# A change to a kernel

A Trainium2 kernel in raw Bass. Each change is traced through the code before it is run; then its result is given, and at the end why.

## The inputs

From the reference program:

~~~python
D_MODEL = 1024
BATCH = 1
SEQ = 2048
DEPTH = 1
D_MIX = D_MODEL
HG_HEADS = 4
HG_DK = 128
HG_DV = 128
HG_WIDTH = HG_HEADS * HG_DV
HG_CHUNK = 64
AT_HEADS = 8
AT_HEAD_DIM = 64
AT_WIDTH = AT_HEADS * AT_HEAD_DIM
DILATED_PATTERNS = ((128, 1), (512, 4), (2048, 16))
ATT_BLOCK = 128
ROPE_THETA = 10000.0
NORM_EPS = 1e-6
IN_SPLITS = (HG_HEADS * HG_DK, HG_HEADS * HG_DK, HG_WIDTH, HG_WIDTH,
             AT_WIDTH, AT_WIDTH, AT_WIDTH, AT_WIDTH)
IN_COLS = sum(IN_SPLITS)
kernel_name = "hgrn2_dilated_attn_parallel_hybrid"
_drawn_inputs = setup_inputs
def setup_inputs(seed: int = 0) -> dict:
    key = jax.random.key(seed)
    ks = jax.random.split(key, 8)
    x = jax.random.normal(ks[0], (BATCH, SEQ, D_MODEL), jnp.float32)
    norm_w = 1.0 + 0.02 * jax.random.normal(ks[1], (DEPTH, D_MODEL), jnp.float32)
    w_in = jax.random.normal(ks[2], (DEPTH, D_MODEL, IN_COLS), jnp.float32) * D_MODEL ** -0.5
    hgrn_lb_logits = 0.5 * jax.random.normal(ks[3], (DEPTH + 1, HG_HEADS * HG_DK), jnp.float32)
    hg_norm_w = 1.0 + 0.02 * jax.random.normal(ks[4], (DEPTH, HG_HEADS * HG_DV), jnp.float32)
    w_out = jax.random.normal(ks[5], (DEPTH, D_MIX, D_MODEL), jnp.float32) * D_MIX ** -0.5
    final_norm_w = 1.0 + 0.02 * jax.random.normal(ks[6], (D_MODEL,), jnp.float32)
    return {"x": x, "norm_w": norm_w, "w_in": w_in, "hgrn_lb_logits": hgrn_lb_logits,
            "hg_norm_w": hg_norm_w, "w_out": w_out, "final_norm_w": final_norm_w}
def setup_inputs(seed=0):
    import zlib
    import numpy as np
    out = dict(_drawn_inputs(seed))
    spreads = {}
    factors = {'norm_w': 4.613, 'hgrn_lb_logits': 2.71, 'hg_norm_w': 7.514, 'final_norm_w': 2.738}
    for name, (base, spread) in spreads.items():
        noise = np.random.default_rng([zlib.crc32(name.encode()), seed]).standard_normal(out[name].shape)
        drawn = base * np.exp(spread * noise) if base else spread * noise
        out[name] = __import__('jax').numpy.asarray(drawn.astype(out[name].dtype))
    for name, factor in factors.items():
        out[name] = (out[name] * factor).astype(out[name].dtype)
    return out
~~~

## The kernel

This version passes the check below. Parts that the changes do not touch are left out, as marked.

~~~python
import itertools
from contextlib import ExitStack
import numpy as np
import concourse.bass as bass
from concourse import mybir
F32 = mybir.dt.float32
F32R = mybir.dt.float32r
I32 = mybir.dt.int32
ALU = mybir.AluOpType
ACT = mybir.ActivationFunctionType
P = 128
SEQ, D = 2048, 1024
KT_N = D // P
TILES = SEQ // P
HG_UNITS, AT_UNITS = 4, 4
DENSE = HG_UNITS
AT_BLOCKS = AT_UNITS * 4
AT_TILES = AT_UNITS * 16
HG_PIECES = 4 * (2 * HG_UNITS + 3)
GC = 256
PIECES = 4
X_SLOTS = 4
Q_SLOTS = 3
NEAR_SLOTS = 3
FAR_SLOTS = 6
AT_SLOTS = 3
MX_SLOTS = 4
BLOCKS = 4
BT = SEQ // BLOCKS
CH = BT // P
HD = 64
EPS = 1e-6
PARTS = 8
# ... lines 34 to 51 stand in the diff
        if n + 1 < AT_BLOCKS:
            groups += [("A", n + 1), ("B", n + 1)]
        groups.append(("Z", n))
    return [(kind, n, part) for kind, n in groups for part in range(PARTS)]
def filler_bank(kind, n):
    if n == 0 and kind != "Z":
        return 0 if kind == "A" else 7
    index = 3 * n + {"A": -1, "B": 0, "Z": 4}[kind]
# ... lines 60 to 64 left out
def far_runs(tile):
    runs, kk, many = [], 0, tile // CH % BLOCKS + 1
    while kk < many:
        run = min(many - kk, FAR_SLOTS - far_slot(tile, kk) % FAR_SLOTS)
# ... lines 69 to 72 left out
    return sum(len(far_runs(z)) for z in range(tile % 2, tile + 1, 2))
def build(nc, x, w_groups, w_units, w_out, norm_w, gate_g, lb_logits, final_w, rope, near_mask, far_mask, tri_masks, out):
    vg_dram = nc.dram_tensor("values_gates", (HG_UNITS, SEQ, GC), F32, kind="Internal").ap()
    v_dram = nc.dram_tensor("values", (2, SEQ, GC), F32, kind="Internal").ap()
    mixed_dram = nc.dram_tensor("mixed", (SEQ, D // 2), F32, kind="Internal").ap()
# ... lines 78 to 80 left out
    with ExitStack() as ctx:
# ... lines 82 to 84 left out
        def sem(name):
            return ctx.enter_context(nc.semaphore(name))
        bank = [ctx.enter_context(nc.psum_tensor(f"bank{i}", [P, 512], F32)) for i in range(8)]
        U_HI, U_LO, W_AT, STAGE, IDENT, SG, VG, ROOM_AT, NW = 0, 16384, 32768, 40960, 41984, 42112, 42368, 42880, 57040
        ROOM = NW - ROOM_AT
        u_hi = at("u_hi", U_HI, [KT_N, SEQ], F32R)
        u_lo = at("u_lo", U_LO, [KT_N, SEQ], F32R)
        w_hi = [at(f"w_hi{s}", W_AT + 4096 * s, [KT_N, GC], F32R) for s in range(2)]
        w_lo = [at(f"w_lo{s}", W_AT + 4096 * s + 2048, [KT_N, GC], F32R) for s in range(2)]
        stage = [at(f"stage{s}", STAGE + 512 * s, [2, GC]) for s in range(2)]
        ident = at("ident", IDENT, [P])
# ... lines 96 to 114 left out
        lb_all, omlb_all = r.take(HG_UNITS), r.take(HG_UNITS)
        lb, omlb = r.take(1), r.take(1)
        lb_in, lb_tmp = r.take(2, HG_UNITS), r.take(HG_UNITS)
        half_neg = r.take(16)
        g_all = r.take(HG_UNITS + 1, P)
        g_cur = r.take(P)
        qb, kb, fb, Ab, Rb, Vb = (r.take(BT) for _ in range(6))
        sgq, osq = r.take(BT), r.take(BT)
        base_k, base_q, lev8, lev16, lev32, lev64 = (r.take(BT) for _ in range(6))
        q_in = r.take(BT)
        st = r.take(CH, P)
        k_tok = r.take(CH, P)
        states = [r.take(CH, P) for _ in range(2)]
        tot = {h: r.take(BT // h) for h in (8, 16, 32, 64, 128)}
        vg_blk = [r.take(CH, GC) for _ in range(2)]
        ms_o, rs_o = r.take(CH), r.take(CH)
# ... lines 131 to 155 left out
        r1, _ = take("r1", [BT])
        t2, t2_at = take("t2", [BT])
        t3, _ = take("t3", [BT])
# ... lines 159 to 161 left out
        far_v, _ = take("far_v", [FAR_SLOTS, P])
        near_v, _ = take("near_v", [NEAR_SLOTS, P])
        p_far, _ = take("p_far", [2, BT])
        far_m, _ = take("far_m", [BT])
        gate, _ = take("gate", [BT])
# ... lines 167 to 170 left out
        w16, _ = take("w16", [2, 2, CH])
# ... lines 172 to 201 left out
        lo_done, vz_ready, sig_done = sem("lo_done"), sem("vz_ready"), sem("sig_done")
        gate_done, gated, vg_stored0 = sem("gate_done"), sem("gated"), sem("vg_stored0")
        vg_stored1, q_ready, f_ready = sem("vg_stored1"), sem("q_ready"), sem("f_ready")
        sq_done, f_read, q_read = sem("sq_done"), sem("f_read"), sem("q_read")
        fk_ready, lev_ready, lev_mm = sem("fk_ready"), sem("lev_ready"), sem("lev_mm")
        lev_read, kt_mm, kt_read = sem("lev_read"), sem("kt_mm"), sem("kt_read")
        u_mm, st_ready, o_mm = sem("u_mm"), sem("st_ready"), sem("o_mm")
        osq_done, rs_done, out_done0 = sem("osq_done"), sem("rs_done"), sem("out_done0")
# ... lines 210 to 215 stand in the diff
        z_done, roped, qk_hi = sem("z_done"), sem("roped"), sem("qk_hi")
        qk_lo, ks_landed, tab_landed = sem("qk_lo"), sem("ks_landed"), sem("tab_landed")
# ... lines 218 to 239 left out
        vg_stored = [vg_stored0, vg_stored1]
        vg_loaded = [vg_loaded0, vg_loaded1]
        out_stored = [out_stored0, out_stored1]
        fill = filler_parts()
        AHEAD = 12
# ... lines 245 to 268 left out
        def vz_bank(t, beside):
            return {"prologue": (bank[7], bank[0]), "hgrn": (bank[7], bank[4]), "dense": (bank[1], bank[2])}[beside][t % 2]
# ... lines 271 to 276 left out
        def _(sp):
            def after(semaphore, value):
                sp.wait_ge(semaphore, value)
                if not isinstance(value, int):
                    sp.sem_inc(passed_sp, 1)
            def load_piece(n, i):
                if not (isinstance(n, int) and 4 * n + i < 2):
                    after(lo_done, n * 4 + (i - 1))
                sp.dma_start(stage[i % 2][:, :, :],
                             w_groups[bass.ds(n, 1), :, 2 * i:2 * i + 2, :].rearrange("a p k c -> (a p) k c"))\
                    .then_inc(w_landed[i % 2], 16)
            def phase1_store(U, t, values=False):
                if values:
                    after(sig_done, U * 16 + (t + 1))
                    sp.dma_start(v_dram[U - HG_UNITS, t * P:(t + 1) * P, :], vg_tile[t % 2][:, :]).then_inc(vg_stored[t % 2], 16)
                    return
                after(gated, U * 16 + (t + 1))
                sp.dma_start(vg_dram[bass.ds(U, 1), t * P:(t + 1) * P, :].rearrange("a t c -> (a t) c"),
                             vg_tile[t % 2][:, :]).then_inc(vg_stored[t % 2], 16)
# ... lines 296 to 305 left out
            sp.dma_start(lb_in, lb_logits).then_inc(lb_landed, 16)
            sp.dma_start(g_all, gate_g).then_inc(g_landed, 16)
            load_x(2)
            load_piece(0, 2)
            load_x(3)
            load_piece(0, 3)
            sp.dma_start(tri, tri_masks).then_inc(tri_landed, 16)
# ... lines 313 to 357 stand in the diff
                sp.dma_start(xr[t % MX_SLOTS][:, :], x[t * P:(t + 1) * P, :]).then_inc(xr_landed[t % MX_SLOTS], 16)
            def load_attended(t):
                sp.dma_start(at_in[t % AT_SLOTS][:, :, :],
                             at_dram.rearrange("(k p) s -> p k s", k=4)[:, :, t * P:(t + 1) * P]).then_inc(at_landed[t % AT_SLOTS], 16)
            def store_output(n):
                v, b = divmod(n, BLOCKS)
                sp.dma_start(at_dram[v * P:(v + 1) * P, b * BT:(b + 1) * BT], wide[:, 0, :]).then_inc(comb_stored, 16)
# ... lines 365 to 370 left out
            def load_near(T):
                v, t = divmod(T, TILES)
                src = v_dram[v // 2, t * P:(t + 1) * P, (v % 2) * P:(v % 2 + 1) * P]
# ... lines 374 to 514 left out
            for t in range(TILES - MX_SLOTS, TILES):
                after(fin_done, t + 1)
                sp.dma_start(out[t * P:(t + 1) * P, :], hh[t % 2][:, :]).then_inc(fin_stored[t % 2], 16)
            after(fin_stored[0], TILES // 2 * 16)
# ... lines 519 to 542 stand in the diff
                pe.wait_ge(xn_done, t + 1)
                if t >= 2:
                    pe.wait_ge(un_done, t - 1)
                for k in range(KT_N):
# ... lines 547 to 550 left out
            x_transposes(1)
            for t in range(TILES):
# ... lines 553 to 617 stand in the diff
                if part == 0:
                    if kind == "A":
                        pe.wait_ge(lo_done, HG_PIECES - 4 if v == 0 else unit_pieces(v)[2])
# ... lines 621 to 635 left out
                sl = slice(b * BT, (b + 1) * BT)
# ... lines 637 to 651 left out
            def output_matmuls(t, half, k):
# ... lines 653 to 672 left out
                yield last
            out_fill = [(t, half, k) for t, half in ((0, 0), (0, 1), (1, 0)) for k in range(KT_N)]
            def between(T, first, many):
                if T <= AT_TILES - 4:
# ... lines 677 to 685 stand in the diff
                    pe.wait_ge(z_done, AT_BLOCKS - 1)
                elif t == 1:
                    pe.wait_ge(z_done, AT_BLOCKS)
                elif t < 4:
# ... lines 690 to 695 left out
            pe.wait_ge(q_read, HG_UNITS * 4 + ONE)
            pe.wait_ge(sig_done, HG_UNITS * 16 + 16)
            for kind in "AB":
# ... lines 699 to 705 stand in the diff
                v, t = divmod(T, TILES)
                own = ks[h][:, :]
                if t == 0:
                    return bass.AP(tensor=own.tensor, offset=own.offset, ap=[own.ap[0], [P, CH], [1, 32]])
# ... lines 710 to 824 left out
        def _(act):
            def split_hi(n, i, slot):
                act.wait_ge(w_landed[i % 2], n * 32 + 16 * (i // 2 + 1))
                nc.scalar.copy(w_hi[slot][:, 2 * i:2 * i + 2, :], stage[i % 2][:, :, :]).then_inc(hi_done, 1)
            def split_unit_hi(piece):
                hi, _, raw = dst_of(piece)
                act.wait_ge(w_landed[piece % 2], 16 * (piece // 2 + 1))
                nc.scalar.copy(hi, raw).then_inc(hi_done, 1)
            def phase1_tile(U, t, beside):
                vz = vz_bank(t, beside)
                act.wait_ge(vz_ready, U * 16 + (t + 1))
                if not (isinstance(U, int) and U == 0 and t < 2):
                    act.wait_ge(vg_stored[t % 2], U * 128 + 16 * (t // 2))
                if isinstance(U, int) and U >= HG_UNITS:
                    nc.scalar.copy(vg_tile[t % 2][:, :], vz[:, 0:GC]).then_inc(sig_done, 1)
# ... lines 840 to 849 stand in the diff
                    if step >= 1:
                        act.wait_ge(xsq_done, step)
                    nc.scalar.activation(xsq, xt[step % X_SLOTS], ACT.Square,
                                         accum_out=ss[:, step:step + 1]).then_inc(xsq_done, 1)
                t = step - 2
                if 0 <= t < TILES:
                    act.wait_ge(un_done, t + 1)
                    nc.scalar.copy(u_hi[:, :, t * P:(t + 1) * P], un[t % 2]).then_inc(uhi_done, 1)
                if step < 3:
                    for i in ((0,), (1, 2), (3,))[step]:
                        split_hi(0, i, 0)
                if step == 3:
                    act.wait_ge(lb_step, 2)
# ... lines 863 to 903 stand in the diff
                nc.scalar.copy(turned[0][:, 0, :], r1[:, :])
                nc.scalar.copy(turned[1][:, 0, :], t3[:, :]).then_inc(qk_hi, 1)
            act.wait_ge(vz_ready, (DENSE + 1) * 16)
# ... lines 907 to 909 left out
                phase1_tile(DENSE + 1, t, "dense")
# ... lines 911 to 1016 left out
        def _(pool):
            def split_lo(n, i, slot):
                pool.wait_ge(hi_done, n * 4 + (i + 1))
                nc.gpsimd.tensor_tensor(w_lo[slot][:, 2 * i:2 * i + 2, :], stage[i % 2][:, :, :],
                                        w_hi[slot][:, 2 * i:2 * i + 2, :].bitcast(F32), ALU.subtract)\
                    .then_inc(lo_done, 1)
            def split_unit_lo(piece):
                hi, lo, raw = dst_of(piece)
                pool.wait_ge(hi_done, piece + 1)
                nc.gpsimd.tensor_tensor(lo, raw, hi.bitcast(F32), ALU.subtract).then_inc(lo_done, 1)
            def phase1_tile(U, t, beside):
                z = vg_tile[t % 2][:, P:GC]
                if not (isinstance(U, int) and U >= HG_UNITS):
                    pool.wait_ge(sig_done, U * 16 + (t + 1))
# ... lines 1031 to 1038 stand in the diff
            nc.gpsimd.affine_select(out=ident[:, :], in_=ident[:, :], compare_op=ALU.not_equal, fill=1.0,
                                    base=0, pattern=[[-1, P]], channel_multiplier=1).then_inc(const_ready, 1)
            own = 2
            for step in range(TILES + 4):
# ... lines 1043 to 1053 left out
                if step == 3:
                    pool.wait_ge(g_landed, 16)
                    nc.gpsimd.tensor_copy(g_cur, g_all[:, 0, :]).then_inc(pool_step, 1)
                    own += 1
# ... lines 1058 to 1095 stand in the diff
                return ap.rearrange("p (m c) -> p c m", c=CH)
            def keys_first(n, pieces):
                pool.wait_ge(lo_done, pieces)
# ... lines 1099 to 1163 left out
        def _(dve):
            count = [0]
            def tick(ins):
                count[0] += 1
                ins.then_inc(dve_step, 1)
                return count[0]
            def settle(upto=None):
                dve.wait_ge(dve_step, upto or count[0])
            def restart():
                settle()
                dve.sem_clear(dve_step)
                count[0] = 0
# ... lines 1176 to 1221 left out
            dve.sem_inc(lev_read, 2)
            def halves(ap, h):
                v_ = ap.rearrange("p (n s h) -> p n s h", s=2, h=h)
                return v_[:, :, 0, :], v_[:, :, 1, :]
            def bc(t_ap, side, h):
# ... lines 1227 to 1235 stand in the diff
                    elif kind == "L":
                        dve.wait_ge(fk_ready, u * 4 + (b + 1 + ONE))
                        dve.wait_ge(q_read, u * 4 + (b + 1 + ONE))
                        dve.wait_ge(lev_mm, u * 20 + (5 * b + 1))
# ... lines 1240 to 1276 left out
                        for l, (h, lev) in enumerate(((8, lev8), (16, lev16), (32, lev32), (64, lev64))):
                            dve.wait_ge(lev_mm, u * 20 + (5 * b + l + 2))
# ... lines 1279 to 1291 stand in the diff
                            k_scaled = tick(tt(k0, k0, bc(tot[h], 1, h)))
                            settle(q_copied)
                            if h < 64:
                                q_scaled = tick(tt(q1, q1, bc(tot[h], 0, h)))
                            else:
                                dve.wait_ge(o_mm, u * 4 + (b + ONE))
# ... lines 1298 to 1302 left out
                    elif kind == "M":
# ... lines 1304 to 1306 left out
                        for l in range(LEVELS):
# ... lines 1308 to 1311 left out
                            src = bank[2 + l % 2][:, :].rearrange("p (c t) -> p c t", c=CH)
                            half = bank[2 + l % 2][:, 0:BT // 2].rearrange("p (c t) -> p c t", c=CH)
                            if l == 0:
                                last = nc.vector.copy_predicated(st, tri[:, l:l + 1, :].to_broadcast([P, CH, P]), src)
                            elif l < 3:
                                h = 4 << l
                                sel = tri[:, l:l + 1, 0:P // 2].to_broadcast([P, CH, P // 2])
                                into = st.rearrange("p c (n s h) -> p c n s h", s=2, h=h)[:, :, :, 1, :]
                                last = nc.vector.copy_predicated(into, sel.rearrange("p c (n h) -> p c n h", h=h),
# ... lines 1321 to 1327 stand in the diff
                        dve.wait_ge(u_mm, u * 4 + (b + 1 + ONE))
                        for c in range(CH):
                            if b == BLOCKS - 1 and c == CH - 1:
# ... lines 1331 to 1339 left out
                        dve.sem_inc(st_ready, 1)
                    elif kind == "Z":
                        dve.wait_ge(rs_done, u * 4 + (b + 1 + ONE))
                        for c in range(CH):
                            last = (nc.vector.scalar_tensor_tensor(
                                out=vg_blk[b % 2][:, c, P:GC], in0=bank[6][:, c * P:(c + 1) * P],
# ... lines 1346 to 1353 stand in the diff
                dve.wait_ge(a_ready, n + 1)
                dve.wait_ge(tab_landed, 16 * (n + 1))
# ... lines 1356 to 1473 left out
                    nc.vector.scalar_tensor_tensor(out=gate_of(n), in0=gate_of(n), scalar=1.0, in1=bank[filler_bank("Z", n)][:, :],
                                                   op0=ALU.add, op1=ALU.mult).then_inc(z_done, 1)
# ... lines 1476 to 1512 left out
    half = HD // 2
# ... lines 1514 to 1521 left out
    step = qi + (CH - 1) * P - np.arange(BT)[None, :]
# ... lines 1523 to 1528 left out
        later = pairs.reshape(P, P // (2 * h), 2, h)[:, :, 1, :].reshape(P, P // 2)
# ... lines 1530 to 1538 left out
    for U in range(HG_UNITS):
# ... lines 1540 to 1571 left out
~~~

## The check

Each version is built for the chip and then run in the instruction-level simulator with its race detector on. The run must end, and the outputs must be finite and agree with the reference within bounds. A version can fail by a data race, a semaphore race, a deadlock, NaN or inf, wrong values, a read of memory that it has not written, or a refusal by the build. The simulator fills memory that was never written with NaN and refuses most reads of bytes that still belong to an earlier tile. The race detector takes semaphore waits and drains, with what follows from them, as order. Queue order serves between TensorE's matmuls and transposes, except in the row-tile case below; on another engine it does not order a compute instruction's write after an earlier compute instruction's read, whatever the distance. It also counts as data races, when nothing orders them, two engines on one PSUM bank and 32-partition quadrant, reads included; two matmuls from different row tiles of one tiling mode into one bank and quadrant; and two Pool instructions in which different Q7 cores both read or both write the same 16 partitions, the cores being counted from each operand's start partition. A wait on an engine's compute instruction covers its earlier compute instructions. Most reads of SBUF or PSUM bytes last written under another tensor's name are refused, padding included.

## Change 1, to the kernel above

~~~diff
--- before.py
+++ after.py
@@ -34,18 +34,43 @@
 LEVELS = 5
 MASKED = -1e30
 ONE = 1
-HG_STEPS = ([("P", 0), ("K", 0), ("L", 0), ("P", 1)] + [("T", t) for t in range(5)]
-            + [("M", 0), ("K", 1), ("L", 1), ("P", 2), ("O", 0), ("T", 5), ("T", 6)]
-            + [("M", 1), ("Z", 0), ("K", 2), ("L", 2), ("P", 3), ("O", 1), ("T", 7), ("T", 8)]
-            + [("M", 2), ("Z", 1), ("K", 3), ("L", 3), ("T", 9), ("O", 2)] + [("T", t) for t in range(10, 15)]
-            + [("M", 3), ("Z", 2), ("T", 15), ("O", 3), ("Z", 3)])
-SPLIT_AT = {"prologue": (1, 4, 7, 10), "hgrn": (8, 10, 11, 13)}
-def tiles_before(kind, b):
-    return sum(k == "T" for k, _ in HG_STEPS[:HG_STEPS.index((kind, b))])
-def odd_before(kind, b):
-    return tiles_before(kind, b) // 2 * 2
-def blocks_before(kind, tile):
-    return sum(k == kind for k, _ in HG_STEPS[:HG_STEPS.index(("T", tile))])
+HG_BLOCKS = HG_UNITS * BLOCKS
+HG_TILES = ((3, 3, 3, 3), (4, 4, 4, 4), (4, 4, 4, 4), (2, 2, 6, 6))
+SPLIT_AT = (1, 4, 7, 10)
+def hg_steps():
+    steps = [("N", 0, 0), ("G", 0, 0), ("G", 0, 1), ("P", 0, 0)] + [("V", 0, i) for i in range(2)]
+    steps += [("G", 0, 2), ("G", 0, 3), ("K", 0, 0), ("L", 0, 0), ("P", 0, 1)]
+    steps += [("V", 0, 2), ("V", 0, 3)] + [("T", 0, t) for t in range(4)]
+    for n in range(HG_BLOCKS):
+        u, b = divmod(n, BLOCKS)
+        tile = sum(HG_TILES[u][:b]) + (4 if u == 0 else 0)
+        tiles = [("T", u, tile + i) for i in range(HG_TILES[u][b])]
+        steps.append(("M", u, b))
+        if n + 1 < HG_BLOCKS:
+            steps += [("K", *divmod(n + 1, BLOCKS)), ("L", *divmod(n + 1, BLOCKS))]
+        if b == 0 and u > 0:
+            steps += [("V", u, 2), ("V", u, 3)]
+        if n + 2 < HG_BLOCKS:
+            steps.append(("P", *divmod(n + 2, BLOCKS)))
+        else:
+            steps += tiles[:2]
+            tiles = tiles[2:]
+        if b == 1:
+            steps += [("H", u, 0), ("H", u, 1)]
+        steps.append(("O", u, b))
+        if b == 1:
+            steps += [("W", u, 0), ("W", u, 1), tiles[0], ("H", u, 2), ("W", u, 2), tiles[1], ("H", u, 3), ("W", u, 3)]
+            tiles = tiles[2:]
+        if b == BLOCKS - 1 and u + 1 < HG_UNITS:
+            steps += [("G", u + 1, 0), ("G", u + 1, 1)] + tiles + [("N", u + 1, 0)]
+            steps += [("V", u + 1, 0), ("V", u + 1, 1), ("G", u + 1, 2), ("G", u + 1, 3)]
+        else:
+            steps += tiles
+        steps.append(("Z", u, b))
+    return steps
+HG_STEPS = hg_steps()
+def steps_before(kind, step):
+    return sum(k == kind for k, _, _ in HG_STEPS[:HG_STEPS.index(step)])
 def filler_parts():
     groups = []
     for n in range(AT_BLOCKS):
@@ -210,6 +235,7 @@
         out_done1, vg_loaded0, vg_loaded1 = sem("out_done1"), sem("vg_loaded0"), sem("vg_loaded1")
         out_stored0, out_stored1, cur_ready = sem("out_stored0"), sem("out_stored1"), sem("cur_ready")
         passed_sp, passed_dve, passed_pool = sem("passed_sp"), sem("passed_dve"), sem("passed_pool")
+        lb_cur = sem("lb_cur")
         rs_half, dve_step, pool_step = sem("rs_half"), sem("dve_step"), sem("pool_step")
         a_ready, b_ready, z_ready = sem("a_ready"), sem("b_ready"), sem("z_ready")
         a_read, b_read, th_done = sem("a_read"), sem("b_read"), sem("th_done")
@@ -313,45 +339,38 @@
             for step in range(TILES + 5):
                 if step >= 5:
                     phase1_store(0, step - 5)
-                if step - 3 in SPLIT_AT["prologue"]:
-                    load_piece(1, SPLIT_AT["prologue"].index(step - 3))
+                if step - 3 in SPLIT_AT:
+                    load_piece(1, SPLIT_AT.index(step - 3))
                 if step + X_SLOTS < TILES:
                     after(xn_done, step + 1)
                     load_x(step + X_SLOTS)
-            def hg_unit(u, last):
-                def load_vg(b):
-                    if b == 0:
-                        after(vg_stored[0], u * 128 + 128)
-                        after(vg_stored[1], u * 128 + 128)
-                    after(out_stored[b % 2], u * 32 + (16 * (b // 2) + ONE))
-                    src = vg_dram[bass.ds(u, 1), b * BT:(b + 1) * BT, :]
-                    sp.dma_start(vg_blk[b % 2], src.rearrange("a (c t) n -> (a t) c n", c=CH))\
-                        .then_inc(vg_loaded[b % 2], 16)
-                for kind, i in HG_STEPS:
-                    if kind == "P":
-                        if i == 0:
-                            load_piece(2 * u + 2, 0)
-                            load_piece(2 * u + 2, 1)
-                            load_vg(0)
-                            load_piece(2 * u + 2, 2)
-                            load_piece(2 * u + 2, 3)
-                            load_vg(1)
-                    elif kind == "Z":
-                        after((out_done0, out_done1)[i % 2], u * 2 + (i // 2 + 1 + ONE))
-                        dst = mixed_dram[i * BT:(i + 1) * BT, bass.ds(u * P, P)]
-                        sp.dma_start(dst.rearrange("(c t) n -> t c n", c=CH), vg_blk[i % 2][:, :, P:GC])\
-                            .then_inc(out_stored[i % 2], 16)
-                        if i < 2:
-                            load_vg(i + 2)
-                    elif kind == "T":
-                        if i in SPLIT_AT["hgrn"]:
-                            load_piece(2 * u + 3, SPLIT_AT["hgrn"].index(i))
-                        phase1_store(u + 1, i, last)
-                        if last and i == TILES - 1:
-                            load_piece(2 * DENSE + 2, 0)
-                            load_piece(2 * DENSE + 2, 1)
-            for u in range(HG_UNITS):
-                hg_unit(u, u == HG_UNITS - 1)
+            def load_vg(u, b):
+                for z in range(2):
+                    after(vg_stored[z], u * 128 + 32 * (b + 1))
+                after(out_stored[b % 2], u * 32 + (16 * (b // 2) + ONE))
+                sp.dma_start(vg_blk[b % 2], vg_dram[u, b * BT:(b + 1) * BT, :].rearrange("(c t) n -> t c n", c=CH))\
+                    .then_inc(vg_loaded[b % 2], 16)
+            for kind, u, i in HG_STEPS:
+                if kind == "N" and u == 0:
+                    load_vg(0, 0)
+                    load_vg(0, 1)
+                elif kind == "G":
+                    load_piece(2 * u + 2, i)
+                elif kind == "H":
+                    load_piece(2 * u + 3, i)
+                elif kind == "Z":
+                    after((out_done0, out_done1)[i % 2], u * 2 + (i // 2 + 1 + ONE))
+                    dst = mixed_dram[i * BT:(i + 1) * BT, u * P:(u + 1) * P]
+                    sp.dma_start(dst.rearrange("(c t) n -> t c n", c=CH), vg_blk[i % 2][:, :, P:GC])\
+                        .then_inc(out_stored[i % 2], 16)
+                    n = BLOCKS * u + i + 2
+                    if n < HG_BLOCKS:
+                        load_vg(*divmod(n, BLOCKS))
+                elif kind == "T":
+                    phase1_store(u + 1, i, u == HG_UNITS - 1)
+                    if u == HG_UNITS - 1 and i == TILES - 1:
+                        load_piece(2 * DENSE + 2, 0)
+                        load_piece(2 * DENSE + 2, 1)
             def load_mixed(t):
                 sp.dma_start(mx[t % MX_SLOTS][:, :], mixed_dram[t * P:(t + 1) * P, :]).then_inc(mx_landed[t % MX_SLOTS], 16)
             def load_residual(t):
@@ -519,24 +538,28 @@
             after(fin_stored[1], TILES // 2 * 16)
         @block.tensor
         def _(pe):
-            def split_matmuls(dst, lhs_hi, lhs_lo, rhs_hi, rhs_lo, tiles=range(KT_N)):
-                for k in tiles:
-                    nc.tensor.matmul(dst, lhs_hi(k), rhs_hi(k), start=(k == 0), stop=False)
-                    nc.tensor.matmul(dst, lhs_hi(k), rhs_lo(k), start=False, stop=False)
+            def split_matmuls(dst, lhs_hi, lhs_lo, rhs_hi, rhs_lo, done):
+                for k in range(KT_N):
+                    yield nc.tensor.matmul(dst, lhs_hi(k), rhs_hi(k), start=(k == 0), stop=False)
+                    yield nc.tensor.matmul(dst, lhs_hi(k), rhs_lo(k), start=False, stop=False)
                     last = nc.tensor.matmul(dst, lhs_lo(k), rhs_hi(k), start=False, stop=(k == KT_N - 1))
-                return last
+                    if k == KT_N - 1:
+                        last.then_inc(done, 1)
+                    yield last
+            def run(matmuls):
+                for _ in matmuls:
+                    pass
             def phase1_tile(U, t, beside):
                 if t == 0:
                     pe.wait_ge(lo_done, U * 8 + 4)
                 if t >= 2:
                     pe.wait_ge(sig_done, U * 16 + (t - 1))
                 if beside == "hgrn" and t % 2:
-                    pe.wait_ge(kt_read, U * 4 + (blocks_before("M", t) - BLOCKS + ONE))
+                    pe.wait_ge(kt_read, steps_before("M", ("T", U - 1, t)) + ONE)
                 sl = slice(t * P, (t + 1) * P)
-                last = split_matmuls(vz_bank(t, beside)[:, 0:GC],
-                                     lambda k: u_hi[:, k, sl], lambda k: u_lo[:, k, sl],
-                                     lambda k: w_hi[0][:, k, :], lambda k: w_lo[0][:, k, :])
-                last.then_inc(vz_ready, 1)
+                yield from split_matmuls(vz_bank(t, beside)[:, 0:GC],
+                                         lambda k: u_hi[:, k, sl], lambda k: u_lo[:, k, sl],
+                                         lambda k: w_hi[0][:, k, :], lambda k: w_lo[0][:, k, :], vz_ready)
             pe.wait_ge(const_ready, 16 + 1)
             pe.sem_inc(lev_mm, LEVELS)
             def x_transposes(t):
@@ -553,65 +576,86 @@
                 if t + 2 < TILES:
                     x_transposes(t + 2)
                 pe.wait_ge(ulo_done, t + 1)
-                phase1_tile(0, t, "prologue")
+                run(phase1_tile(0, t, "prologue"))
             level_ops = [(base_k, base_q), (lev8, lev8), (lev16, lev16), (lev32, lev32), (lev64, lev64)]
-            def hg_unit(u):
-                for kind, b in HG_STEPS:
-                    if kind == "P":
-                        if b == 0:
-                            pe.wait_ge(lo_done, u * 8 + 8)
-                            pe.wait_ge(sig_done, u * 16 + 16)
-                        sl = slice(b * BT, (b + 1) * BT)
-                        pe.wait_ge(q_read, u * 4 + (b + ONE))
-                        split_matmuls(bank[0][:, :], lambda k: w_hi[1][:, k, 0:P], lambda k: w_lo[1][:, k, 0:P],
-                                      lambda k: u_hi[:, k, sl], lambda k: u_lo[:, k, sl]).then_inc(q_ready, 1)
-                        pe.wait_ge(f_read, u * 4 + (b + ONE))
-                        last = split_matmuls(bank[1][:, :], lambda k: w_hi[1][:, k, P:GC], lambda k: w_lo[1][:, k, P:GC],
-                                             lambda k: u_hi[:, k, sl], lambda k: u_lo[:, k, sl])
-                        last.then_inc(f_ready, 1)
-                    elif kind == "M":
-                        pe.wait_ge(lev_ready, u * 4 + (b + 1 + ONE))
-                        pe.wait_ge(kt_read, u * 4 + (b + ONE))
-                        pe.wait_ge(sig_done, u * 16 + (16 + odd_before("M", b)))
-                        for c in range(CH):
-                            last = nc.tensor.transpose(bank[4][:, c * P:(c + 1) * P], kb[:, c * P:(c + 1) * P], ident[:, :])
-                        last.then_inc(kt_mm, 1)
-                        for l, (ka, qa) in enumerate(level_ops):
-                            pe.wait_ge(lev_read, u * (4 * LEVELS) + (b * LEVELS + l + 1))
-                            for c in range(CH):
-                                if 0 < l < LEVELS - 1:
-                                    later = qa[:, c * P:(c + 1) * P].rearrange("p (n s h) -> p n s h", s=2, h=4 << l)[:, :, 1, :]
-                                    last = nc.tensor.matmul(bank[2 + l % 2][:, c * P // 2:(c + 1) * P // 2],
-                                                            ka[:, c * P:(c + 1) * P], later, start=True, stop=True)
-                                elif l == 0:
-                                    last = nc.tensor.matmul(bank[2 + l % 2][:, c * P:(c + 1) * P], ka[:, c * P:(c + 1) * P],
-                                                            qa[:, c * P:(c + 1) * P], start=True, stop=True)
-                                else:
-                                    last = nc.tensor.matmul(bank[2 + l % 2][0:64, c * P + 64:(c + 1) * P],
-                                                            ka[:, c * P:c * P + 64], qa[:, c * P + 64:(c + 1) * P],
-                                                            start=True, stop=True)
-                            last.then_inc(lev_mm, 1)
-                        pe.wait_ge(kt_read, u * 4 + (b + 1 + ONE))
-                        pe.wait_ge(vg_loaded[b % 2], u * 32 + 16 * (b // 2 + 1))
-                        pe.wait_ge(st_ready, u * 4 + (b + ONE))
-                        for c in range(CH):
-                            last = nc.tensor.matmul(bank[5][:, c * P:(c + 1) * P], k_tok[:, c, :], vg_blk[b % 2][:, c, 0:P],
+            COMPACT = 3
+            def queries(u, b):
+                if b == 0:
+                    pe.wait_ge(lo_done, u * 8 + 8)
+                    if u == 0:
+                        pe.wait_ge(sig_done, TILES)
+                sl = slice(b * BT, (b + 1) * BT)
+                pe.wait_ge(q_read, u * 4 + (b + ONE))
+                yield from split_matmuls(bank[0][:, :], lambda k: w_hi[1][:, k, 0:P], lambda k: w_lo[1][:, k, 0:P],
+                                         lambda k: u_hi[:, k, sl], lambda k: u_lo[:, k, sl], q_ready)
+            def forgets(u, b):
+                sl = slice(b * BT, (b + 1) * BT)
+                pe.wait_ge(f_read, u * 4 + (b + ONE))
+                yield from split_matmuls(bank[1][:, :], lambda k: w_hi[1][:, k, P:GC], lambda k: w_lo[1][:, k, P:GC],
+                                         lambda k: u_hi[:, k, sl], lambda k: u_lo[:, k, sl], f_ready)
+            def scan_block(u, b, beside, many):
+                pe.wait_ge(lev_ready, u * 4 + (b + 1 + ONE))
+                pe.wait_ge(kt_read, u * 4 + (b + ONE))
+                pe.wait_ge(sig_done, TILES + steps_before("T", ("M", u, b)) // 2 * 2)
+                for c in range(CH):
+                    last = nc.tensor.transpose(bank[4][:, c * P:(c + 1) * P], kb[:, c * P:(c + 1) * P], ident[:, :])
+                last.then_inc(kt_mm, 1)
+                for l, (ka, qa) in enumerate(level_ops):
+                    pe.wait_ge(lev_read, u * (4 * LEVELS) + (b * LEVELS + l + 1))
+                    for c in range(CH):
+                        if l == COMPACT:
+                            last = nc.tensor.matmul(bank[2 + l % 2][0:64, c * 64:(c + 1) * 64], ka[:, c * P:c * P + 64],
+                                                    qa[:, c * P + 64:(c + 1) * P], start=True, stop=True)
+                        elif 0 < l < LEVELS - 1:
+                            later = qa[:, c * P:(c + 1) * P].rearrange("p (n s h) -> p n s h", s=2, h=4 << l)[:, :, 1, :]
+                            last = nc.tensor.matmul(bank[2 + l % 2][:, c * P // 2:(c + 1) * P // 2],
+                                                    ka[:, c * P:(c + 1) * P], later, start=True, stop=True)
+                        elif l == 0:
+                            last = nc.tensor.matmul(bank[2 + l % 2][:, c * P:(c + 1) * P], ka[:, c * P:(c + 1) * P],
+                                                    qa[:, c * P:(c + 1) * P], start=True, stop=True)
+                        else:
+                            last = nc.tensor.matmul(bank[2 + l % 2][0:64, c * P + 64:(c + 1) * P],
+                                                    ka[:, c * P:c * P + 64], qa[:, c * P + 64:(c + 1) * P],
                                                     start=True, stop=True)
-                        last.then_inc(u_mm, 1)
-                    elif kind == "O":
-                        pe.wait_ge(st_ready, u * 4 + (b + 1 + ONE))
-                        pe.wait_ge(out_done0, u * 2 + (b + 1) // 2 + ONE)
-                        pe.wait_ge(out_done1, u * 2 + (b // 2 + ONE))
-                        for c in range(CH):
-                            nc.tensor.matmul(bank[6][:, c * P:(c + 1) * P], st[:, c, :], vg_blk[b % 2][:, c, 0:P],
-                                             start=True, stop=False)
-                            last = nc.tensor.matmul(bank[6][:, c * P:(c + 1) * P], q_in[:, c * P:(c + 1) * P],
-                                                    states[b % 2][:, c, :], start=False, stop=True)
-                        last.then_inc(o_mm, 1)
-                    elif kind == "T":
-                        phase1_tile(u + 1, b, "hgrn")
-            for u in range(HG_UNITS):
-                hg_unit(u)
+                    last.then_inc(lev_mm, 1)
+                    run(itertools.islice(beside, many))
+                pe.wait_ge(kt_read, u * 4 + (b + 1 + ONE))
+                pe.wait_ge(vg_loaded[b % 2], u * 32 + 16 * (b // 2 + 1))
+                pe.wait_ge(st_ready, u * 4 + (b + ONE))
+                for c in range(CH):
+                    last = nc.tensor.matmul(bank[5][:, c * P:(c + 1) * P], k_tok[:, c, :], vg_blk[b % 2][:, c, 0:P],
+                                            start=True, stop=True)
+                last.then_inc(u_mm, 1)
+                run(beside)
+            def read_out(u, b):
+                pe.wait_ge(st_ready, u * 4 + (b + 1 + ONE))
+                pe.wait_ge(out_done0, u * 2 + (b + 1) // 2 + ONE)
+                pe.wait_ge(out_done1, u * 2 + (b // 2 + ONE))
+                for c in range(CH):
+                    nc.tensor.matmul(bank[6][:, c * P:(c + 1) * P], st[:, c, :], vg_blk[b % 2][:, c, 0:P],
+                                     start=True, stop=False)
+                    last = nc.tensor.matmul(bank[6][:, c * P:(c + 1) * P], q_in[:, c * P:(c + 1) * P],
+                                            states[b % 2][:, c, :], start=False, stop=True)
+                last.then_inc(o_mm, 1)
+            def value_tile(u, t):
+                yield from phase1_tile(u + 1, t, "hgrn")
+            started = set()
+            for at_, (kind, u, b) in enumerate(HG_STEPS):
+                if kind == "P":
+                    if (kind, u, b) not in started:
+                        run(queries(u, b))
+                    run(forgets(u, b))
+                elif kind == "M":
+                    after_it = next((k, v, z) for k, v, z in HG_STEPS[at_ + 1:] if k in "PT")
+                    started.add(after_it)
+                    if after_it[0] == "P":
+                        scan_block(u, b, queries(*after_it[1:]), 3)
+                    else:
+                        scan_block(u, b, value_tile(*after_it[1:]), 5)
+                elif kind == "O":
+                    read_out(u, b)
+                elif kind == "T" and (kind, u, b) not in started:
+                    run(value_tile(u, b))
             def filler_matmuls(kind, n, part):
                 v, b = divmod(n, BLOCKS)
                 bk = bank[filler_bank(kind, n)]
@@ -677,9 +721,6 @@
                     return itertools.chain.from_iterable(filler_matmuls(*f) for f in fillers(T, first, many))
                 at_ = 6 * (T - (AT_TILES - 3)) + first - 2
                 return itertools.chain.from_iterable(output_matmuls(*f) for f in out_fill[max(at_, 0):at_ + many])
-            def run(matmuls):
-                for _ in matmuls:
-                    pass
             def mixed_transposes(t):
                 pe.wait_ge(mx_landed[t % MX_SLOTS], 16 * (t // MX_SLOTS + 1))
                 if t == 0:
@@ -699,7 +740,7 @@
                 for part in range(PARTS):
                     filler(kind, 0, part)
             for t in range(TILES):
-                phase1_tile(DENSE + 1, t, "dense")
+                run(phase1_tile(DENSE + 1, t, "dense"))
             for kind, n, part in fill[0:AHEAD]:
                 filler(kind, n, part)
             def key_tiles(h, T):
@@ -840,10 +881,8 @@
                 else:
                     nc.scalar.copy(vg_tile[t % 2][:, :], vz[:, 0:GC])
                     nc.scalar.activation(sg_tile[t % 2][:, :], vz[:, P:GC], ACT.Sigmoid).then_inc(sig_done, 1)
-                if t in SPLIT_AT.get(beside, ()):
-                    if beside == "hgrn":
-                        act.wait_ge(f_ready, U * 4)
-                    split_hi(2 * U + 1, SPLIT_AT[beside].index(t), 1)
+                if beside == "prologue" and t in SPLIT_AT:
+                    split_hi(1, SPLIT_AT.index(t), 1)
             for step in range(TILES + 4):
                 if step < TILES:
                     act.wait_ge(x_landed[step % X_SLOTS], 16 * (step // X_SLOTS + 1))
@@ -863,41 +902,39 @@
                     nc.scalar.activation(lb_in, lb_in, ACT.Exp).then_inc(lb_step, 1)
                 if step >= 4:
                     phase1_tile(0, step - 4, "prologue")
-            def hg_unit(u):
-                for kind, b in HG_STEPS:
-                    if kind == "P":
-                        if b == 0:
-                            act.wait_ge(vz_ready, u * 16 + 16)
-                            for i in (0, 1):
-                                split_hi(2 * u + 2, i, 0)
-                        act.wait_ge(q_ready, u * 4 + (b + 1))
-                        act.wait_ge(q_read, u * 4 + (b + ONE))
-                        nc.scalar.activation(sgq, bank[0][:, :], ACT.Sigmoid).then_inc(sq_done, 1)
-                        if b == 0:
-                            for i in (2, 3):
-                                split_hi(2 * u + 2, i, 0)
-                    elif kind == "K":
-                        act.wait_ge(f_ready, u * 4 + (b + 1))
-                        act.wait_ge(lev_ready, u * 4 + (b + ONE))
-                        act.wait_ge(kt_mm, u * 4 + (b + ONE))
-                        nc.scalar.activation(fb, bank[1][:, :], ACT.Sigmoid)
-                        nc.scalar.activation(kb, bank[1][:, :], ACT.Sigmoid, scale=-1.0).then_inc(f_read, 1)
-                    elif kind == "M":
-                        act.wait_ge(kt_mm, u * 4 + (b + 1 + ONE))
-                        act.wait_ge(u_mm, u * 4 + (b + ONE))
-                        nc.scalar.copy(k_tok.rearrange("p c k -> p (c k)"), bank[4][:, :]).then_inc(kt_read, 1)
-                    elif kind == "O":
-                        act.wait_ge(o_mm, u * 4 + (b + 1 + ONE))
-                        act.wait_ge(osq_done, u * 4 + (b + ONE))
-                        act.wait_ge(rs_done, u * 4 + (b + ONE))
-                        for c in range(CH):
-                            last = nc.scalar.activation(osq[:, c * P:(c + 1) * P], bank[6][:, c * P:(c + 1) * P],
-                                                        ACT.Square, accum_out=ms_o[:, c:c + 1])
-                        last.then_inc(osq_done, 1)
-                    elif kind == "T":
-                        phase1_tile(u + 1, b, "hgrn")
-            for u in range(HG_UNITS):
-                hg_unit(u)
+            for kind, u, b in HG_STEPS:
+                if kind == "V":
+                    if b == 0:
+                        act.wait_ge(vz_ready, u * 16 + 16)
+                    split_hi(2 * u + 2, b, 0)
+                elif kind == "W":
+                    if b == 0:
+                        act.wait_ge(f_ready, u * 4 + 4)
+                    split_hi(2 * u + 3, b, 1)
+                elif kind == "P":
+                    act.wait_ge(q_ready, u * 4 + (b + 1))
+                    act.wait_ge(q_read, u * 4 + (b + ONE))
+                    nc.scalar.activation(sgq, bank[0][:, :], ACT.Sigmoid).then_inc(sq_done, 1)
+                elif kind == "K":
+                    act.wait_ge(f_ready, u * 4 + (b + 1))
+                    act.wait_ge(lev_ready, u * 4 + (b + ONE))
+                    act.wait_ge(kt_mm, u * 4 + (b + ONE))
+                    nc.scalar.activation(fb, bank[1][:, :], ACT.Sigmoid)
+                    nc.scalar.activation(kb, bank[1][:, :], ACT.Sigmoid, scale=-1.0).then_inc(f_read, 1)
+                elif kind == "M":
+                    act.wait_ge(kt_mm, u * 4 + (b + 1 + ONE))
+                    act.wait_ge(u_mm, u * 4 + (b + ONE))
+                    nc.scalar.copy(k_tok.rearrange("p c k -> p (c k)"), bank[4][:, :]).then_inc(kt_read, 1)
+                elif kind == "O":
+                    act.wait_ge(o_mm, u * 4 + (b + 1 + ONE))
+                    act.wait_ge(osq_done, u * 4 + (b + ONE))
+                    act.wait_ge(rs_done, u * 4 + (b + ONE))
+                    for c in range(CH):
+                        last = nc.scalar.activation(osq[:, c * P:(c + 1) * P], bank[6][:, c * P:(c + 1) * P],
+                                                    ACT.Square, accum_out=ms_o[:, c:c + 1])
+                    last.then_inc(osq_done, 1)
+                elif kind == "T":
+                    phase1_tile(u + 1, b, "hgrn")
             def queries_keys_hi(n):
                 act.wait_ge(roped, n + 1)
                 act.wait_ge(k_second, n + 1)
@@ -1031,8 +1068,8 @@
                     nc.gpsimd.tensor_tensor(z, z, sg_tile[t % 2][:, :], ALU.mult).then_inc(gate_done, 1)
                     pool.wait_ge(gate_done, U * 16 + (t + 1))
                     nc.gpsimd.tensor_tensor(z, z, g_cur, ALU.mult).then_inc(gated, 1)
-                if t in SPLIT_AT[beside]:
-                    split_lo(2 * U + 1, SPLIT_AT[beside].index(t), 1)
+                if beside == "prologue" and t in SPLIT_AT:
+                    split_lo(1, SPLIT_AT.index(t), 1)
             nc.gpsimd.memset(ident[:, :], 0.0).then_inc(pool_step, 1)
             nc.gpsimd.memset(half_neg, -0.5).then_inc(pool_step, 1)
             pool.wait_ge(pool_step, 2)
@@ -1058,38 +1095,37 @@
                 if step >= 4:
                     phase1_tile(0, step - 4, "prologue")
             pool.wait_ge(lb_ready, 1)
-            def hg_unit(u):
-                for kind, b in HG_STEPS:
-                    if kind == "P":
-                        if b == 0:
-                            pool.wait_ge(fk_ready, u * 4 + ONE)
-                            pool.wait_ge(gated, u * 16 + 16)
-                            nc.gpsimd.tensor_copy(lb, lb_all[:, bass.ds(u, 1)])
-                            nc.gpsimd.tensor_copy(omlb, omlb_all[:, bass.ds(u, 1)])
-                            nc.gpsimd.tensor_copy(g_cur, g_all[:, bass.ds(u + 1, 1), :].rearrange("p a b -> p (a b)"))\
-                                .then_inc(cur_ready, 1)
-                            pool.wait_ge(cur_ready, u + 1)
-                            for i in range(PIECES):
-                                split_lo(2 * u + 2, i, 0)
-                    elif kind == "K":
-                        pool.wait_ge(f_read, u * 4 + (b + 1 + ONE))
-                        pool.sem_inc(passed_pool, 1)
-                        nc.gpsimd.tensor_scalar(fb, fb, omlb[:, 0:1], lb[:, 0:1], ALU.mult, ALU.add)
-                        nc.gpsimd.tensor_scalar(kb, kb, omlb[:, 0:1], None, ALU.mult).then_inc(fk_ready, 1)
-                    elif kind == "O":
-                        pool.wait_ge(osq_done, u * 4 + (b + 1 + ONE))
-                        if b % 2 == 0:
-                            pool.wait_ge(out_done1, u * 2 + (b // 2 + ONE))
-                        else:
-                            pool.wait_ge(out_done0, u * 2 + (b + 1) // 2 + ONE)
-                        pool.sem_inc(passed_pool, 1)
-                        nc.gpsimd.tensor_scalar(rs_o, ms_o, 1.0 / P, EPS, ALU.mult, ALU.add).then_inc(rs_half, 1)
-                        pool.wait_ge(rs_half, u * 4 + (b + 1))
-                        nc.gpsimd.tensor_tensor(rs_o, rs_o, half_neg[:, 0:CH], ALU.pow).then_inc(rs_done, 1)
-                    elif kind == "T":
-                        phase1_tile(u + 1, b, "hgrn")
-            for u in range(HG_UNITS):
-                hg_unit(u)
+            for kind, u, b in HG_STEPS:
+                if kind == "N":
+                    pool.wait_ge(gated, u * 16 + 16)
+                    nc.gpsimd.tensor_copy(g_cur, g_all[:, u + 1, :]).then_inc(cur_ready, 1)
+                    pool.wait_ge(cur_ready, u + 1)
+                elif kind == "V":
+                    split_lo(2 * u + 2, b, 0)
+                elif kind == "W":
+                    split_lo(2 * u + 3, b, 1)
+                elif kind == "K":
+                    if b == 0:
+                        pool.wait_ge(fk_ready, u * 4 + ONE)
+                        nc.gpsimd.tensor_copy(lb, lb_all[:, u:u + 1])
+                        nc.gpsimd.tensor_copy(omlb, omlb_all[:, u:u + 1]).then_inc(lb_cur, 1)
+                        pool.wait_ge(lb_cur, u + 1)
+                    pool.wait_ge(f_read, u * 4 + (b + 1 + ONE))
+                    pool.sem_inc(passed_pool, 1)
+                    nc.gpsimd.tensor_scalar(fb, fb, omlb[:, 0:1], lb[:, 0:1], ALU.mult, ALU.add)
+                    nc.gpsimd.tensor_scalar(kb, kb, omlb[:, 0:1], None, ALU.mult).then_inc(fk_ready, 1)
+                elif kind == "O":
+                    pool.wait_ge(osq_done, u * 4 + (b + 1 + ONE))
+                    if b % 2 == 0:
+                        pool.wait_ge(out_done1, u * 2 + (b // 2 + ONE))
+                    else:
+                        pool.wait_ge(out_done0, u * 2 + (b + 1) // 2 + ONE)
+                    pool.sem_inc(passed_pool, 1)
+                    nc.gpsimd.tensor_scalar(rs_o, ms_o, 1.0 / P, EPS, ALU.mult, ALU.add).then_inc(rs_half, 1)
+                    pool.wait_ge(rs_half, u * 4 + (b + 1))
+                    nc.gpsimd.tensor_tensor(rs_o, rs_o, half_neg[:, 0:CH], ALU.pow).then_inc(rs_done, 1)
+                elif kind == "T":
+                    phase1_tile(u + 1, b, "hgrn")
             for i in range(4):
                 split_lo(2 * DENSE + 2, i, 0)
             def classes(ap):
@@ -1227,9 +1263,11 @@
                 v_ = t_ap.rearrange("p (n s) -> p n s", s=2)[:, :, side]
                 return v_[:, :, None].to_broadcast([P, v_.shape[1], h])
             restart()
-            def hg_unit(u):
-                for kind, b in HG_STEPS:
-                    if kind == "P":
+            def hg_part():
+                for kind, u, b in HG_STEPS:
+                    if kind == "N" and u > 0:
+                        restart()
+                    elif kind == "P":
                         dve.wait_ge(sq_done, u * 4 + (b + 1))
                         settle()
                         tt(qb, bank[0][:, :], sgq).then_inc(q_read, 1)
@@ -1279,13 +1317,17 @@
                             if l == 0:
                                 settle()
                                 k_scaled = q_scaled = count[0]
-                            l0, l1 = halves(lev, h)
+                            if h == 32:
+                                l0, l1 = (lev.rearrange("p (c s n h) -> p c s n h", s=2, n=2, h=h)[:, :, z] for z in range(2))
+                            else:
+                                l0, l1 = halves(lev, h)
                             q0, q1 = halves(qb, h)
                             k0, k1 = halves(kb, h)
                             settle(k_scaled)
-                            k_copied = tick(nc.vector.tensor_copy(l0, k0))
+                            to_copy = [z.rearrange("p (c n) h -> p c n h", n=2) if h == 32 else z for z in (k0, q1)]
+                            k_copied = tick(nc.vector.tensor_copy(l0, to_copy[0]))
                             settle(q_scaled)
-                            q_copied = tick(nc.vector.tensor_copy(l1, q1))
+                            q_copied = tick(nc.vector.tensor_copy(l1, to_copy[1]))
                             pair = tot[h].rearrange("p (n s) -> p n s", s=2)
                             tick(tt(tot[2 * h], pair[:, :, 0], pair[:, :, 1]))
                             settle(k_copied)
@@ -1321,7 +1363,7 @@
                                                                  half.rearrange("p c (n h) -> p c n h", h=h))
                             elif l == 3:
                                 tick(nc.vector.tensor_copy(st[0:32, :, 32:64], half[0:32, :, 0:32]))
-                                last = nc.vector.tensor_copy(st[64:96, :, 96:128], half[64:96, :, 32:64])
+                                last = nc.vector.tensor_copy(st[64:96, :, 96:128], half[32:64, :, 32:64])
                             else:
                                 last = nc.vector.tensor_copy(st[0:64, :, 64:128], src[0:64, :, 64:128])
                             last.then_inc(lev_read, 1)
@@ -1346,8 +1388,7 @@
                                 scalar=rs_o[:, c:c + 1], in1=vg_blk[b % 2][:, c, P:GC], op0=ALU.mult, op1=ALU.mult))
                         last.then_inc((out_done0, out_done1)[b % 2], 1)
                 restart()
-            for u in range(HG_UNITS):
-                hg_unit(u)
+            hg_part()
             def classes(ap):
                 return ap.rearrange("p (m c) -> p c m", c=CH)
             def rope_a(n):
~~~

### Trace

1. Hunks in order.
 - The schedule becomes one list of (kind, unit, index) over 16 blocks. New kinds are N, G, H, V, W.
 - New semaphore `lb_cur`.
 - SP: `load_vg` waits per block on `vg_stored`; weight pieces are placed by G and H.
 - PE: `split_matmuls` becomes a generator. `scan_block` runs matmuls of the next P or T between levels. Level 3 writes `bank[3][0:64, c*64:(c+1)*64]`.
 - ACT and Pool: splits move to V and W; Pool copies `g_cur` at N and `lb`, `omlb` at K.
 - DVE: `restart()` moves to N with u > 0; `lev32` gets a new layout; one copy reads `half[32:64]`.

2. List. Unit 0 emits tiles 0..3 up front, then 3 per block from `+ (4 if u == 0 else 0)`: 4+12 = 16. Units 1 and 2 give 4x4. Unit 3 gives 2+2+6+6, so block 2 starts at tile 4 and block 3 at tile 10. Block b == 1 always has the two tiles that `tiles[0]` and `tiles[1]` need. P(n+2) sits in step n, so P(0,0) and P(0,1) come from the head and all 16 appear once.

3. Weight pieces. Is `lo_done` still counted in piece order? Pool runs V(0,0..3), W(0,0..3), V(1,0..1), V(1,2..3), W(1,..): pieces 2, 3, 4, 5 up to 9. `phase1_tile` for U waits 8U+4 (piece 2U); `queries` for u waits 8u+8 (piece 2u+1). Both match. SP's `load_piece(n, i)` waits n*4+i-1, the piece two back in the same `stage` slot. G(1,2) needs 17, which V(1,0) gives, and V(1,0) stands before it.

4. Overwrite of weights. Slot 0: V(u,0) has `act.wait_ge(vz_ready, u * 16 + 16)`, after every matmul of phase U = u. Slot 1: W(u,0) waits `f_ready` 4u+4, made by P(u,3) in step 4u+1 before O(u,1). The Pool half follows `hi_done`. Ordered.

5. Removed wait: `sig_done` at P for u > 0. Could T(1,0) or T(1,1) overwrite banks 7 or 4 that ACT still reads? M(1,0) comes first on PE and waits 16 + 16 = 32, all tiles of U = 1. At M(0,1), 7 tiles give 16+6 = 22: index 6 is even and lives in bank 7, while odd tile 5 has been read. So bank 4 is free for the transposes.

6. The other way: an odd tile in bank 4 waits `kt_read` for all M's before it plus ONE. T(3,5) waits 15+1, the ACT copy of block 14. The tiles interleaved inside a scan are 4 and 10, both in bank 7, and they wait 64+3 and 64+9, which ACT has reached before that M. T(0,1) waits only ONE, and at this point P(0,0)'s `sig_done` wait of 16 has passed.

7. Does interleaving stall? M(0,0) runs `queries(0,2)`, which waits `q_read` 2+ONE, from DVE's P(0,1), listed before M(0,0). `forgets(0,2)` waits `f_read` 2+ONE from ACT's K(0,1). That needs `kt_mm` of M(0,0), already issued. At M(u,2), `queries(u+1,0)` waits for W(u,3), which all queues place in step 1. The `u_mm` waits on ACT concern the previous block. In step 14, T(3,5) precedes O(3,2); ACT's T(3,4) follows M and K(3,3), neither of which needs O(3,2).

8. DVE L(n+1) waits `o_mm` for block n at h = 64. Is that a cycle with PE's O(n)? PE's O(n) needs `st_ready`; the `u_mm` wait and `dve.sem_inc(st_ready, 1)` stand in DVE's M(n), before L(n+1). It also needs `out_done` of n-1, and Z(n-1) now precedes M(n). No cycle, also across units.

9. Accumulation. Interleaved groups use bank 0 or 7, the scan 2, 3, 4, 5. The Trainium skill's PSUM page says a first matmul clears bits over its own bank and quadrants only, so the partial sums survive. `islice` advances 3 of 24 five times, then `run(beside)` finishes; 5 each exhausts 24. `started` stops a second run.

10. Level 3 by hand. `lev32` per chunk: columns 0:64 hold key blocks at tokens 0:32 and 64:96; columns 64:128 hold query blocks 32:64 and 96:128. `k0` is [P, 8, 32], split to [P, 4, 2, 32], the shape of `l0`; `l1` takes `q1`. The scaling uses `k0` and `q1`, not the level buffer. Output rows 0:32 and columns 0:32 go to `st[0:32, :, 32:64]`; rows 32:64 and columns 32:64 go to `st[64:96, :, 96:128]`. `half` has 64 columns per chunk, matching c*64. Index 3 of `level_ops` is `lev32`, so COMPACT is right. All 128 columns are written before the read.

11. The copy from partition 32 to 64: the Trainium skill's VectorE page restricts two SBUF inputs starting in different quadrants. This has one PSUM input, 32 wide, on quadrant starts. It crosses lanes by quadrants; no page states a ban or the permission outright, so some doubt remains.

12. `load_vg(u, b)` waits 128u + 32(b+1) on both parities: two tiles of 16 each per block. Could two stores in flight meet it? Tile t+2 is stored after `gated`, which follows ACT's wait for store t on that semaphore, so they are serial. `out_stored` for (u+1, 0) wants 32(u+1)+ONE, given by Z(u,2). U = 1 tiles 0..3 were stored in SP's earlier steps.

13. Pool. N(u) waits `gated` 16u+16 before writing `g_cur`, then `cur_ready`. K with b = 0 waits `fk_ready` 4u+ONE, covering earlier readers of `lb` and `omlb`; `lb_cur` covers both copies. `g_all` index 4 exists.

14. DVE restart. It settles, then clears a semaphore only DVE is shown waiting on. It stands after M(u-1,3) and L(u,0), before Z. A count kept over N would break, but those seen (`k_scaled`, `q_copied`) live inside one L. Lines 1240 to 1276 and 1331 to 1339 are left out. The settle in N still covers M(u-1,3) before M(u,0).

15. Tail. After T(3,15), pieces (10,0) and (10,1) wait 39 and 40, met by W(3,3). The dense tiles now go through `run`.

16. Forecast: pass. The riskiest access is the `half[32:64]` read, closed by the compact matmul writing [0:64] and the `lev_mm` count; next is bank 4 at unit borders, closed by the `sig_done` wait in `scan_block`. Remaining doubt lies in hidden DVE lines around the unit border.

Verdict before the run: it passes the check (chance of passing: 77 in 100).

### Result

The version passed the check. It also gave the right result on a Trainium2 chip.

## Why change 1 passed

A near version deadlocked:

~~~text
DeadlockException: Deadlock detected!
simulate(): machine quiescent with 13 timeline(s) still parked — deadlock:
  Core 0: ACT waits for PE, PE waits for ACT.
  Core 0: ACT is stuck at I-10688 (EventSemaphore, just before kernel.py:882): vz_ready (Sem119) is 32 and must be >= 33. PE I-2956 (Matmult, kernel.py:545) would add 1, but comes 24 instructions after I-2932, where PE is stuck; 53 more instructions would add to it.
  Core 0: PE is stuck at I-2932 (EventSemaphore, just before kernel.py:543): sig_done (Sem120) is 32 and must be >= 34. ACT I-10690 (Activation, kernel.py:883) would add 1, but comes 2 instructions after I-10688, where ACT is stuck; 63 more instructions would add to it.
[cut]
~~~

From that version to this one:

~~~diff
--- before.py
+++ after.py
@@ -643,10 +643,10 @@
             for at_, (kind, u, b) in enumerate(HG_STEPS):
                 if kind == "P":
-                    if (u, b) not in started:
+                    if (kind, u, b) not in started:
                         run(queries(u, b))
                     run(forgets(u, b))
                 elif kind == "M":
                     after_it = next((k, v, z) for k, v, z in HG_STEPS[at_ + 1:] if k in "PT")
-                    started.add(after_it[1:])
+                    started.add(after_it)
                     if after_it[0] == "P":
                         scan_block(u, b, queries(*after_it[1:]), 3)
@@ -655,5 +655,5 @@
                 elif kind == "O":
                     read_out(u, b)
-                elif kind == "T" and (u, b) not in started:
+                elif kind == "T" and (kind, u, b) not in started:
                     run(value_tile(u, b))
             def filler_matmuls(kind, n, part):
~~~

The tightest place is the bookkeeping for work begun early. `scan_block` consumes the generator of the next P or T step, and `started` must suppress the run of that generator, and only that one, later in PE's list. The set now holds `(kind, u, b)`, because `started.add(after_it)` keeps the kind, and both tests ask for `(kind, u, b) not in started`.

P and T share index pairs: P(1,0) is a query block, T(1,0) is tile 0 of phase U = 2. In the near version M(0,2), M(0,3) and M(1,0) added `(1, 0)`, `(1, 1)` and `(1, 2)` for P steps, so PE skipped T(1,0), T(1,1) and T(1,2). `(1, 3)` is added only at M(1,1), so T(1,3) ran first. It waited `sig_done` for 2*16 + (3-1) = 34, while ACT waited `vz_ready` for 2*16 + 1 = 33: the two waits in the message, both at 32. Counting all such collisions gives 3 + 3 + 4 = 10 lost tiles, so 96 - 10 = 86 increments, 54 past 32, matching the message's one plus 53.

The rule comes from the code and the message: each `vz_ready` increment that ACT counts on must be issued once by PE.

The trace in hindsight. Step 7 decided the verdict, since it followed the interleaved generators through the queue order, with step 9 adding that `started` stops a second run. Step 9 did not ask whether the set could suppress a step of another kind; the code closes that with the kind in the key. The chip result supports the partition 32 to 64 copy that step 11 left in doubt. The pass also settles step 14, which rested partly on left-out DVE lines.

To carry over. When work is started early and a set records it so that its later step is skipped, check that the set's key separates every kind of step that shares the same indices, and count the semaphore increments that remain.
